# A change to a kernel

A Trainium2 kernel in raw Bass. Each change is traced through the code before it is run; then its result is given, and at the end why.

## The inputs

From the reference program:

~~~python
D_MODEL = 1024
BATCH = 1
SEQ = 512
DEPTH = 1
D_MIX = D_MODEL
ATTN_WIDTH = D_MIX // 2
HEAD_DIM = 64
N_HEADS = ATTN_WIDTH // HEAD_DIM
CONV_WIDTH = D_MIX - ATTN_WIDTH
CONV_GROUPS = CONV_WIDTH // HEAD_DIM
CONV_K = 31
D_IN = 3 * ATTN_WIDTH + N_HEADS + 2 * CONV_WIDTH
D_FF = int(math.ceil((8 * D_MODEL / 3) / 256) * 256)
Q_BLOCK = 128
N_MOD = 6
EPS = 1e-6
DEPTH_2 = 2
N_A_LAYERS = DEPTH_2 // 2
N_B_LAYERS = DEPTH_2 - N_A_LAYERS
M_EXPAND = 2
M_D_INNER = M_EXPAND * D_MODEL
M_HEADDIM = 64
M_HEADS = M_D_INNER // M_HEADDIM
M_GROUPS = 4
M_D_STATE = 128
M_D_CONV = 4
M_CHUNK = 128
M_CONV_DIM = M_D_INNER + 2 * M_GROUPS * M_D_STATE
M_IN_DIM = 2 * M_D_INNER + 2 * M_GROUPS * M_D_STATE + M_HEADS
SB_HEAD_DIM = 64
SB_HEADS = D_MODEL // SB_HEAD_DIM
SB_WIDTH = SB_HEADS * SB_HEAD_DIM
SB_BLOCK = 128
_drawn_inputs = setup_inputs
def setup_inputs(seed=0):
    out = dict(first_inputs(seed))
    for name, value in second_inputs(seed + 1).items():
        if name != "x":
            out[name + "_2"] = value
    return out
def setup_inputs(seed=0):
    import zlib
    import numpy as np
    out = dict(_drawn_inputs(seed))
    spreads = {}
    factors = {'conv_b': 8.0,
     'conv_ln_g': 3.706,
     'conv_ln_b': 8.0,
     'mix_pre_g': 2.847,
     'mix_post_g': 3.576,
     'ffn_pre_g': 2.721,
     'ffn_post_g': 4.053,
     'ada_b': 3.491,
     'ada_b_2': 4.789,
     'norm_g_2': 2.669,
     'm_conv_b_2': 8.0,
     'm_d_2': 11.914,
     'm_norm_g_2': 4.145,
     'kv_ada_b_2': 8.0,
     'kv_norm_g_2': 8.0}
    for name, (base, spread) in spreads.items():
        noise = np.random.default_rng([zlib.crc32(name.encode()), seed]).standard_normal(out[name].shape)
        drawn = base * np.exp(spread * noise) if base else spread * noise
        out[name] = __import__('jax').numpy.asarray(drawn.astype(out[name].dtype))
    for name, factor in factors.items():
        out[name] = (out[name] * factor).astype(out[name].dtype)
    return out
~~~

## The kernel

This version passes the check below. Parts that the changes do not touch are left out, as marked.

~~~python
from contextlib import ExitStack
import numpy as np
import concourse.bass as bass
from concourse import mybir
F32 = mybir.dt.float32
F32R = mybir.dt.float32r
ALU = mybir.AluOpType
ACT = mybir.ActivationFunctionType
AX = mybir.AxisListType
P = 128
S = 512
TB = S // P
D = 1024
KT = D // P
EPS = 1e-6
NEG = -1.0e30
AW = D // 2
HD = 64
H1 = AW // HD
CT = AW // P
CK = 31
DFF = 2816
FT = DFF // P
MI = 2 * D
MT = MI // P
MH = MI // HD
MG = 4
MN = 128
XT = (MI + 2 * MG * MN) // P
MK = 4
H2 = D // HD
SEGS = [("conv", CT), ("q1", AW // 256), ("k1", AW // 256), ("v1", AW // 256), ("wo", KT // 2),
        ("ffn_in", FT), ("ffn_out", FT // 2), ("xbc", XT // 2), ("z", MT // 2), ("m_out", MT // 2),
        ("k2", KT // 2), ("v2", KT // 2), ("q2", KT // 2), ("z2", KT // 2), ("sb_out", KT // 2)]
FIRST = {}
NPAN = 0
for _name, _n in SEGS:
    FIRST[_name] = NPAN
    NPAN += _n
COUNT = dict(SEGS)
MOD = dict(sh1=0, sc1=8, g1=16, sh2=24, sc2=32, g2=40, msh=48, msc=56, mg=64, kvsh=72, kvsc=80, ssh=88,
           ssc=96, sg=104)
NMOD = 112
NADA = NMOD // 2
ADA_C2 = 24
ADA_FIRST = 10
ADA_OWN = 8
VEC = {}
NVEC = 0
for _name, _n in [("c", KT), ("c2", KT), ("ada_b", NMOD), ("mix_pre", KT), ("mix_post", KT), ("ffn_pre", KT),
                  ("ffn_post", KT), ("conv_w", CT * CK), ("conv_b", CT), ("ln_g", CT), ("ln_b", CT),
                  ("norm2", 2 * KT), ("mconv_w", XT * MK), ("mconv_b", XT), ("m_norm", MT), ("m_d", MT),
                  ("kv_norm", KT), ("final", KT), ("b_f", 1), ("dt_bias", 1), ("a_log", 1)]:
    VEC[_name] = (NVEC, _n)
    NVEC += _n
CST = dict(ident=0, upper=1, neg_after=2, neg_from=3, ones=4)
def at(c, i):
    return c + 2 * i
def pairs(e, n, body):
    if n // 2 >= 2:
        with e.Fori(0, n // 2) as i:
            for u in range(2):
                body(i, u)
    else:
        for i in range(n // 2):
            for u in range(2):
                body(i, u)
    if n % 2:
        body(n // 2, 0)
def build(nc, x_in, panels, ada, vecs, cst, w_f, w_dt, x_kept, ac_rows, out):
    ctx = ExitStack()
    with ctx:
        def sem(name):
            return ctx.enter_context(nc.semaphore(name))
        def sbuf(scope, name, shape, dt=F32):
            return scope.enter_context(nc.sbuf_tensor(name, shape, dt))
# ... lines 77 to 81 left out
        hhi = sbuf(ctx, "hhi", [P, KT, S], F32R)
        hlo = sbuf(ctx, "hlo", [P, KT, S], F32R)
# ... lines 84 to 86 left out
        ada_raw = sbuf(ctx, "ada_raw", [P, 2, KT, 256])
# ... lines 88 to 91 left out
        cs = sbuf(ctx, "cs", [P, 2, KT])
# ... lines 93 to 95 left out
        ps = ctx.enter_context(nc.psum_tensor("ps", [P, 8, S], F32))
        MODB = 4
        ident = consts[:, CST["ident"], :]
        ones = consts[:, CST["ones"], :]
        ident_r = exact[:, CST["ident"], :]
        def v(name, i=None, n=None):
            a, w = VEC[name]
            if i is None:
                return vec[:, a:a + w]
            return vec[:, a + i:a + i + (n or 1)]
# ... lines 106 to 110 left out
        panels_used = sem("panels_used")
        pair_free = [sem("pair_free0"), sem("pair_free1")]
        ada_landed = [sem("ada_landed0"), sem("ada_landed1")]
# ... lines 114 to 116 left out
        acc_ready = sem("acc_ready")
        mod_done = sem("mod_done")
# ... lines 119 to 125 left out
        def load_panel(e, c, i):
            if c + (0 if isinstance(i, int) else 0) >= 2 or not isinstance(i, int):
                e.wait_ge(lo_split, at(c - 1, i))
            e.dma_start(raw[:, c % 2, :, :].rearrange("p t n -> p (t n)"),
                        panels[at(c, i)]).then_inc(w_landed[c % 2], 16)
        def load_ada(e, c, i):
            if c >= ADA_OWN + 2:
                e.wait_ge(acc_ready, at(c - 1, i))
            e.dma_start(ada_raw[:, c % 2, :, :].rearrange("p k n -> p (k n)"),
                        ada[at(c, i)]).then_inc(ada_landed[c % 2], 16)
        def split_hi(e, c, i):
            e.wait_ge(w_landed[c % 2], (c // 2 + i + 1) * 16)
            if c >= 2 or not isinstance(i, int):
                e.wait_ge(panels_used, at(c - 1, i))
            e.activation(whi[:, c % 2, :, :], raw[:, c % 2, :, :], ACT.Copy).then_inc(hi_split, 1)
        def split_lo(e, c, i):
            e.wait_ge(hi_split, at(c + 1, i))
            e.tensor_tensor(wlo[:, c % 2, :, :], raw[:, c % 2, :, :], whi[:, c % 2, :, :].bitcast(F32),
                            ALU.subtract).then_inc(lo_split, 1)
        def ada_reduce(e, c, i, sums=None):
            e.wait_ge(ada_landed[c % 2], (c // 2 + i + 1 - ADA_OWN // 2) * 16)
            which = 0 if c < ADA_C2 else 1
            e.tensor_tensor(ada_raw[:, c % 2, :, :], ada_raw[:, c % 2, :, :],
                            cs[:, which, :].unsqueeze(2).to_broadcast([P, KT, 256]),
                            ALU.mult).then_inc(ada_mul, 1)
            for width, before, done in ((4, ada_mul, ada_add), (2, ada_add, ada_add2), (1, ada_add2, acc_ready)):
                e.wait_ge(before, at(c + 1 - ADA_FIRST, i))
                if width == 1 and sums is None:
                    e.wait_ge(mod_done, at(c - 1, i))
                part = ada_raw[:, c % 2, 0:width, :]
                e.tensor_tensor((ada_acc[:, c % 2, :] if sums is None else sums).unsqueeze(1) if width == 1 else part, part,
                                ada_raw[:, c % 2, width:2 * width, :], ALU.add).then_inc(done, 1)
        def ada_columns(e, c, i):
            e.wait_ge(acc_ready, at(c + 1, i))
            for b in range(2):
                col = c * 2 + i * 4 + b
# ... lines 162 to 167 stand in the diff
            e.tensor_tensor(mod[:, lo:hi], ps[:, bank, lo:hi], v("ada_b")[:, lo:hi], ALU.add).then_inc(mod_read, 1)
        PASSES = ((whi, 0), (whi, 1), (wlo, 0))
        def in_panel(e, c, qc, i, src, by_token):
            e.wait_ge(lo_split, at(c + 1, i))
            e.wait_ge(pair_free[qc % 2], qc // 2 + 1 + i)
            for b in range(TB if by_token else 2):
                for k in range(KT):
                    for n, (w, part) in enumerate(PASSES):
                        flags = dict(start=(k == 0 and n == 0), stop=(k == KT - 1 and n == 2))
                        if by_token:
                            o = ps[:, 2 * (qc % 2) + b // 2, (b % 2) * 256:(b % 2) * 256 + 256]
                            mm = e.matmul(o, src[part][:, k, b * P:(b + 1) * P],
                                          w[:, c % 2, 2 * k:2 * k + 2, :], **flags)
                        else:
                            mm = e.matmul(ps[:, 2 * (qc % 2) + b, :], w[:, c % 2, 2 * k + b, :],
                                          src[part][:, k, :], **flags)
            mm.then_inc(panels_used, 1)
        def out_projection(e, name, parts, ready=None):
            c0, n = FIRST[name], COUNT[name]
            per = n // len(parts)
            def panel(c, i, src, k0, first, last):
                e.wait_ge(lo_split, at(c + 1, i))
# ... lines 190 to 197 left out
                mm.then_inc(panels_used, 1)
            for s, src in enumerate(parts):
                lo = 1 if s == 0 else 0
                hi = per - 1 if s == len(parts) - 1 else per
# ... lines 202 to 218 left out
        def stream(e, name, *, load=False, hi=False, lo=False, keep_last=0):
            c0, n = FIRST[name], COUNT[name]
            def step(i, u):
                if load:
                    load_panel(e, c0 + u + 4, i)
                if hi:
                    split_hi(e, c0 + u + 2, i)
                if lo:
                    split_lo(e, c0 + u + 2, i)
            ahead = 4 if load else 2
            whole = min(n, NPAN - ahead - c0)
            if whole == n:
                pairs(e, n - keep_last, step)
            else:
                for k in range(whole):
                    step(k // 2, k % 2)
        def out_block(name, parts):
            with nc.Block() as block:
                @block.sync
                def _(sp):
                    stream(sp, name, load=True, keep_last=1)
                @block.scalar
                def _(act):
                    act.activation(warm[:], ones[:, 0:1], ACT.Sqrt)
                    stream(act, name, hi=True, keep_last=1)
                @block.vector
                def _(dve):
                    stream(dve, name, lo=True, keep_last=1)
                @block.tensor
                def _(pe):
                    out_projection(pe, name, parts)
# ... lines 250 to 252 left out
        warm = sbuf(ctx, "warm", [P, 1])
        ORDER = [7, 6, 0, 1, 2, 3, 4, 5]
        def boundary(post, gate, targets, final=False, mods=None, room=None, panel=None, count=1, split=True,
# ... lines 256 to 263 left out
            with ExitStack() as tmp:
# ... lines 265 to 274 left out
                with nc.Block() as block:
                    if split and panel:
                        @block.sync
                        def _(sp):
                            load_panel(sp, panel[0] + 3, 0)
# ... lines 280 to 301 left out
                    def _(pe):
                        for s in norms:
# ... lines 304 to 310 left out
                            for j in range(KT):
                                pe.wait_ge(*n_("sq_ready", (KT if s and normed else 0) + j + 1))
                                pe.matmul(ps[:, bank, :], ones, sq[:, j % 3, :], start=j == 0,
                                          stop=j == KT - 1).then_inc(N["ss_used"], 1)
                            if late and s == 0:
                                a0, a1, sums = late
                                pe.wait_ge(*n_("std_ready", 1))
                                pe.wait_ge(acc_ready, a1)
# ... lines 319 to 325 stand in the diff
                            c, qc = panel
                            pe.wait_ge(pair_free[qc % 2], qc // 2 + 1)
                            pe.wait_ge(lo_split, c + 1)
# ... lines 329 to 339 left out
                            mm.then_inc(panels_used, 1)
                            for r in range(1, count):
                                in_panel(pe, c + r, qc + r, 0, (thi, tlo), False)
                    @block.vector
                    def _(dve):
                        if mods:
                            read_mod(dve, *mods)
                            dve.wait_ge(mod_read, read_counts[mods])
                        if normed:
                            dve.tensor_tensor(coef[:, 0, :], v(post), m(gate), ALU.mult).then_inc(N["coef_ready"], 1)
                        def target_coefs():
                            for t, (gain, sc, sh, thi, tlo) in enumerate(targets):
                                dve.scalar_tensor_tensor(out=coef[:, 1 + t, :], in0=m(sc), scalar=1.0, in1=gain,
                                                         op0=ALU.add, op1=ALU.mult).then_inc(N["coef_ready"], 1)
# ... lines 354 to 396 left out
                        for t, (gain, sc, sh, thi, tlo) in enumerate(targets):
                            if not t:
                                dve.wait_ge(*n_("coef_ready", normed + nt))
                            def lo(k):
                                n = t * KT + k
                                dve.wait_ge(*n_("hi_ready", n + 1))
                                dve.scalar_tensor_tensor(out=tlo[:, k, :], in0=h0[:, k % 2, :],
                                                         scalar=m(sh)[:, k:k + 1], in1=thi[:, k, :].bitcast(F32),
                                                         op0=ALU.add, op1=ALU.subtract).then_inc(N["lo_ready"], 1)
# ... lines 406 to 415 left out
                    if normed:
                        @block.gpsimd
                        def _(pool):
                            for j in range(0, KT, 2):
                                k = ORDER[j]
                                pool.wait_ge(*n_("scaled", j + 1))
                                pool.tensor_tensor(x[:, k, :], x[:, k, :], y[:, k, :],
                                                   ALU.add).then_inc(N["x_new0"], 1)
                    if final:
                        @block.sync
                        def _(sp):
                            for k in range(KT):
                                sp.wait_ge(*n_("out_ready", k + 1))
                                sp.dma_start(out[k], y[:, k, :]).then_inc(N["out_stored"], 16)
                            sp.wait_ge(N["out_stored"], 16 * KT)
            for name, n in (("y_kept", normed), ("sq_ready", KT * len(norms)), ("ss_used", KT * len(norms)),
                            ("std_ready", len(norms)), ("rs_ready", len(norms)), ("scaled", KT * normed), ("x_new0", KT // 2 * fresh),
# ... lines 433 to 439 stand in the diff
            dve.wait_ge(ws_ready, base + 2)
            dve.tensor_copy(whi_s[:, :, 0:n], raw_s[:, :, 0:n]).then_inc(ws_ready, 1)
            dve.wait_ge(ws_ready, base + 3)
            dve.tensor_tensor(wlo_s[:, :, 0:n], raw_s[:, :, 0:n], whi_s[:, :, 0:n].bitcast(F32),
                              ALU.subtract).then_inc(ws_ready, 1)
        def small_projection(pe, whi_s, wlo_s, ready):
            pe.wait_ge(ws_ready, ready)
            for k in range(KT):
                for n, (w, part) in enumerate(((whi_s, hhi), (whi_s, hlo), (wlo_s, hhi))):
# ... lines 449 to 483 left out
        with ExitStack() as seg:
# ... lines 485 to 519 left out
                def _(act):
                    act.wait_ge(setup, 32)
                    act.activation(cs[:].rearrange("p a b -> p (a b)"), vec[:, 0:2 * KT],
                                   ACT.Silu).then_inc(ada_chain, 1)
                    act.activation(exact[:], consts[:, 0:4, :], ACT.Copy)
                    act.wait_ge(x_landed, 16)
                    for k in range(KT):
                        if k >= 3:
                            act.wait_ge(xss, k - 2)
                        act.activation(xsq[:, k % 3, :], x[:, k, :], ACT.Square).then_inc(xsq_ready, 1)
                    act.wait_ge(xss, KT)
                    act.wait_ge(pair_free[0], 1)
                    act.activation(rs0[:], ps[:, 0, :], ACT.Sqrt, bias=eps[:, 0:1], scale=1.0 / D).then_inc(x_std, 1)
                    split_hi(act, 0, 0)
                    split_hi(act, 1, 0)
                @block.gpsimd
                def _(pool):
                    pool.wait_ge(ada_chain, 1)
                    for c in range(ADA_FIRST):
                        if BY[c] == "P":
                            pool.wait_ge(*landed(c))
                            pool.tensor_tensor(landing(c), landing(c),
                                               cs[:, 0, :].unsqueeze(2).to_broadcast([P, KT, 256]),
                                               ALU.mult).then_inc(first_mul, 1)
# ... lines 544 to 599 left out
            boundary("none", None, [(v("mix_pre"), "sc1", "sh1", hhi, hlo)], mods=(0, ADA_FIRST),
                     panel=(0, 0), split=False, given=rs0[:])
        with ExitStack() as kept:
            macc = sbuf(kept, "macc", [P, 8, 256])
            with ExitStack() as seg:
# ... lines 605 to 615 left out
                sel = sbuf(seg, "sel", [P, H1], F32R)
# ... lines 617 to 622 left out
                ncum = lsq[0:H1, 2, :]
# ... lines 624 to 628 left out
                A = {k: sem("a1_" + k) for k in ("tap", "sel", "lf", "nc_hi", "nc", "qkhi", "hfree",
# ... lines 630 to 633 left out
                a0, w0 = ADA_FIRST, FIRST["wo"]
                DENSE = 7
                scale = HD ** -0.5
                units = [divmod(n, TB) for n in range(NU)]
                PLACE = {4: 4, 5: 6, 6: 8, 7: 5, 8: 7, 9: 9}
# ... lines 639 to 646 stand in the diff
                    j = min(at_hand, key=lambda j: ((j, left[j] - 1) in TAPS[-1:], left[j]))
                    TAPS.append((j, left[j]))
                    left[j] += 1
                TAP_NO = {jt: n for n, jt in enumerate(TAPS)}
                def conv_taps(dve, n0, n1):
                    for n in range(n0, min(n1, len(TAPS))):
                        j, tap = TAPS[n]
                        w = v("conv_w", j * CK + tap)
                        src = u[:, j, tap:tap + S]
                        if tap == 0:
                            dve.tensor_scalar(cv[:, j, :], src, w, v("conv_b", j), ALU.mult,
                                              ALU.add).then_inc(A["tap"], 1)
                        else:
                            dve.wait_ge(A["tap"], TAP_NO[j, tap - 1] + 1)
                            dve.scalar_tensor_tensor(out=cv[:, j, :], in0=src, scalar=w, in1=cv[:, j, :],
                                                     op0=ALU.mult, op1=ALU.add).then_inc(A["tap"], 1)
                with nc.Block() as block:
                    @block.sync
                    def _(sp):
                        sp.dma_start(wf_raw[:].rearrange("p k n -> p (k n)"), w_f).then_inc(small_landed, 16)
                        order = ["w4", "a12", "w5", "a13", "w6", "w7", "w8", "w9", "w10", "w11", "w12", "a14", "w13", "a15",
                                 "a16", "a17", "a18", "w14", "a19", "a20", "w15", "a21", "w16"]
                        for kind, j in ((one[0], int(one[1:])) for one in order):
                            if kind == "a":
                                load_ada(sp, j, 0)
                            else:
                                sp.wait_ge(lo_split, j - 1)
                                sp.dma_start(raw[:, j % 2, :, :].rearrange("p t n -> p (t n)"),
# ... lines 675 to 683 stand in the diff
                    def _(pe):
                        for c in range(1, DENSE):
# ... lines 686 to 693 stand in the diff
                            nw = max(nk, 2 * P)
                            if n == 0:
                                pe.wait_ge(pair_free[0], 4)
                                pe.wait_ge(pair_free[1], 4)
                                pe.wait_ge(A["nc"], 2)
                                pe.wait_ge(A["sel"], 3)
# ... lines 700 to 743 left out
                        def project(m):
# ... lines 745 to 765 left out
                            if r == KT - 1:
                                mm.then_inc(A["half"], 1)
                                if b == 1:
                                    pe.sem_inc(panels_used, 1)
# ... lines 770 to 776 left out
                        def mean():
                            pe.wait_ge(A["tap"], len(TAPS))
                            pe.wait_ge(mod_read, read_counts[(10, 12)])
                            for j in range(CT):
                                mm = pe.matmul(ps[:, 4, :], ones, cv[:, j, :], start=j == 0, stop=j == CT - 1)
                            mm.then_inc(A["mean"], 1)
                        def variance():
                            pe.wait_ge(A["centred"], CT)
                            for j in range(CT):
                                pe.wait_ge(A["sq"], j + 1)
                                mm = pe.matmul(ps[:, 4, :], ones, lsq[:, j, :], start=j == 0, stop=j == CT - 1)
# ... lines 788 to 793 stand in the diff
                                for _ in range(half):
                                    project(m)
                                    m += 1
# ... lines 797 to 838 left out
                    def _(act):
                        for s in range(DENSE):
                            pair = s % 2
# ... lines 842 to 912 left out
                        act.activation(lrs[:], ps[:, 4, :], ACT.Sqrt, bias=eps[:, 0:1], scale=1.0 / AW).then_inc(A["std"], 1)
                        split_hi(act, w0 + 2, 0)
                        act.wait_ge(panels_used, 10)
                        for j in range(CT):
                            act.wait_ge(A["scaled"], j + 1)
                            act.activation(lsq[:, j, :], cv[:, j, :], ACT.Silu, bias=v("ln_b", j)).then_inc(A["silu"], 1)
                            act.wait_ge(A["silu"], j + 1)
                            act.activation(hhi[:, CT + j, :], lsq[:, j, :], ACT.Copy).then_inc(A["chi"], 1)
                        act.activation(warm[:], ones[:, 0:1], ACT.Sqrt)
                        for r in range(3, 5):
                            split_hi(act, w0 + r, 0)
                    @block.vector
# ... lines 925 to 935 stand in the diff
                        for s in range(DENSE):
                            pair = s % 2
                            bank = ps[:, 2 * pair:2 * pair + 2, :]
                            if s < 4:
                                dve.wait_ge(sg_ready, s + 1)
                                ins = dve.tensor_tensor(u[:, s, CK - 1:], ps[:, 2 * pair, :], sg[:, pair, :], ALU.mult)
                                ins.then_inc(pair_free[pair], 1)
                                dve.wait_ge(pair_free[pair], s // 2 + 2)
                                if s == 0:
                                    dve.wait_ge(pad_ready, 1)
                            elif s == 4:
                                dve.wait_ge(A["qkhi"], 1)
                                dve.scalar_tensor_tensor(out=qlo[:, 0:2, :], in0=bank, scalar=scale,
                                                         in1=qhi[:, 0:2, :].bitcast(F32), op0=ALU.mult,
                                                         op1=ALU.subtract).then_inc(pair_free[pair], 1)
                            elif s == 5:
                                dve.wait_ge(A["qkhi"], 2)
                                dve.tensor_tensor(klo[:, 0:2, :], bank, khi[:, 0:2, :].bitcast(F32),
                                                  ALU.subtract).then_inc(pair_free[pair], 1)
# ... lines 955 to 994 left out
                        for n in range(NU + 4):
# ... lines 996 to 1011 left out
                            if n == NU:
                                dve.wait_ge(A["mean"], 1)
                                for j in range(CT):
                                    dve.scalar_tensor_tensor(out=cv[:, j, :], in0=ps[:, 4, :], scalar=-1.0 / AW,
                                                             in1=cv[:, j, :], op0=ALU.mult,
                                                             op1=ALU.add).then_inc(A["centred"], 1)
                        assert done_taps >= len(TAPS)
# ... lines 1019 to 1024 left out
                        split_lo(dve, w0 + 2, 0)
                        for j in range(CT):
                            dve.wait_ge(A["chi"], j + 1)
                            dve.tensor_tensor(hlo[:, CT + j, :], lsq[:, j, :], hhi[:, CT + j, :].bitcast(F32),
                                              ALU.subtract).then_inc(A["clo"], 1)
                        for r in range(3, 5):
                            split_lo(dve, w0 + r, 0)
# ... lines 1032 to 1088 stand in the diff
            assert MH * TB == P
            dtq = sbuf(seg, "dtq", [P, P])
            acq = sbuf(seg, "acq", [P, P])
            state = sbuf(seg, "state", [P, MG, MI // MG])
            dt_seq = sem("dt_seq")
            rows_stored = sem("rows_stored")
# ... lines 1095 to 1101 stand in the diff
                wd_lo = sbuf(tmp, "wd_lo", [P, KT, P], F32R)
                dtt = sbuf(tmp, "dtt", [P, 4, P])
                one_row = sbuf(tmp, "one_row2", [P, P])
# ... lines 1105 to 1107 left out
                xs_ready = sem("xs_ready")
                with nc.Block() as block:
                    @block.sync
# ... lines 1111 to 1127 stand in the diff
                        def step(i, r):
                            pair = (q0 + r) % 2
                            act.wait_ge(panels_used, at(c0 + r + 1, i))
                            for b in range(2):
# ... lines 1132 to 1134 left out
                                act.activation(xbc[:, bass.ds(t, 1), :], ps[:, 2 * pair + b, :], ACT.Identity,
                                               bias=vec[:, bass.ds(bc, 1)],
                                               scale=vec[:, bass.ds(wc, 1)]).then_inc(tap0, 1)
                            split_hi(act, c0 + r + 2, i)
                            act.wait_ge(taps, 6 * r + 6 + i * 12)
                            for half in (1, 0):
                                both = xbc[:, bass.ds(2 * r + i * 4, 2), half * 256:half * 256 + 256]
                                act.activation(both, both, ACT.Silu).then_inc(xs_ready, 1)
                        pairs(act, 4, step)
# ... lines 1144 to 1146 left out
                    def _(dve):
# ... lines 1148 to 1150 left out
                        def step(i, r):
                            pair = (q0 + r) % 2
                            for s in range(1, MK):
                                for b in range(2):
# ... lines 1155 to 1160 left out
                                    ins = dve.scalar_tensor_tensor(
                                        out=xbc[:, bass.ds(t, 1), s:S], in0=ps[:, 2 * pair + b, 0:S - s],
                                        scalar=vec[:, bass.ds(wc, 1)], in1=xbc[:, bass.ds(t, 1), s:S],
                                        op0=ALU.mult, op1=ALU.add)
                                    ins.then_inc(taps, 1)
                            dve.wait_ge(taps, 6 * r + 6 + i * 12)
                            dve.sem_inc(pair_free[pair], 1)
                            split_lo(dve, c0 + r + 2, i)
                        pairs(dve, 4, step)
# ... lines 1170 to 1172 left out
                        dve.tensor_tensor(dtq[:], dtt[:, 2, :], dtt[:, 1, :], ALU.add).then_inc(dt_seq, 1)
                        dve.tensor_scalar(aneg[:, 1:2], aneg[:, 0:1], -1.0, None, ALU.mult).then_inc(dt_seq, 1)
                        dve.wait_ge(dt_seq, 4)
                        dve.tensor_scalar(dtt[:, 3, :], dtq[:], aneg[:, 1:2], None, ALU.mult).then_inc(dt_seq, 1)
                        dve.wait_ge(dt_seq, 5)
# ... lines 1178 to 1194 stand in the diff
            NN = TB * NB
            c0, q0, cm = FIRST["z"], 44, FIRST["m_out"]
            IN_LAYING = [4, 4, 4, 0]
# ... lines 1198 to 1220 left out
            def lo_part(dve, g):
                for t in range(4 * g, 4 * g + 4):
                    hi, lo = hi_lo(t)
                    dve.wait_ge(G["hi"], t + 1)
                    dve.tensor_tensor(lo, xbc[:, t, :], hi.bitcast(F32), ALU.subtract).then_inc(G["lo"], 1)
# ... lines 1226 to 1229 left out
            with ExitStack() as tmp:
# ... lines 1231 to 1251 left out
                with nc.Block() as block:
# ... lines 1253 to 1271 left out
                    def _(pe):
# ... lines 1273 to 1361 left out
                        def m_panel(k):
# ... lines 1363 to 1368 left out
                            for j in range(4):
                                parts = hi_lo(4 * g + j)
# ... lines 1371 to 1384 left out
                    def _(act):
# ... lines 1386 to 1389 left out
                        def take_z(p):
                            pair = (q0 + p) % 2
# ... lines 1392 to 1457 left out
                    def _(pool):
                        for n in range(NN):
                            c, b = n // NB, n % NB
                            pool.wait_ge(M["dec"], n + 1)
                            pool.wait_ge(M["cbm"], c + 1)
                            pool.tensor_tensor(dec[:, n % 2, :, :], dec[:, n % 2, :, :],
                                               cb[:, b // 2, :].unsqueeze(1).to_broadcast([P, HB, P]),
                                               ALU.mult).then_inc(M["mat"], 1)
# ... lines 1466 to 1556 left out
        with ExitStack() as seg:
# ... lines 1558 to 1569 left out
            c0, q0 = FIRST["k2"], 52
# ... lines 1571 to 1590 left out
            with nc.Block() as block:
                @block.sync
                def _(sp):
                    for r in range(2):
                        load_ada(sp, NADA - 2 + r, 0)
                    for j in range(4, 6):
                        sp.wait_ge(lo_split, c0 + j - 1)
                        sp.dma_start(raw[:, (c0 + j) % 2, :, :].rearrange("p t n -> p (t n)"),
                                     panels[place(j)]).then_inc(w_landed[(c0 + j) % 2], 16)
                    sp.dma_start(x_kept, x[:]).then_inc(x_stored, 16)
                    for j in range(6, 20):
                        sp.wait_ge(lo_split, c0 + j - 1)
                        sp.dma_start(raw[:, (c0 + j) % 2, :, :].rearrange("p t n -> p (t n)"),
                                     panels[place(j)]).then_inc(w_landed[(c0 + j) % 2], 16)
                    sp.wait_ge(B["t_done"], NU)
                    sp.wait_ge(B["olo"], KT)
                    sp.dma_start(x[:], x_kept).then_inc(x_back, 16)
                @block.gpsimd
                def _(pool):
                    for r in range(2):
                        ada_reduce(pool, NADA - 2 + r, 0)
                    for n in range(NU):
                        nk = (n % TB + 1) * P
                        pool.wait_ge(B["rest"], n + 1)
                        pool.tensor_tensor(sig[:, n % 3, :, 0:nk], sig[:, n % 3, :, 0:nk],
                                           rest[:, n % 2, :, S - nk + 1:S + 1], ALU.mult).then_inc(B["am"], 1)
                @block.tensor
                def _(pe):
# ... lines 1619 to 1667 left out
                    def project(n, kt):
                        mh, r = divmod(n, STEPS)
                        name, i, b, c = half_of(mh)
                        if r == 0 and kt == 0:
                            if b == 0:
                                pe.wait_ge(lo_split, c + 1)
                            if mh >= 2:
                                before, ib, _, _ = half_of(mh - 2)
# ... lines 1676 to 1749 left out
                def _(act):
                    for j in range(9):
                        pair = (q0 + j) % 2
# ... lines 1753 to 1809 left out
                def _(dve):
                    dve.memset(zero[:], 0.0).then_inc(B["zero"], 1)
                    dve.memset(rest[:, :, :, S:S + 1], 1.0).then_inc(B["zero"], 1)
                    for j in range(9):
                        pair = (q0 + j) % 2
# ... lines 1815 to 1892 left out
def kernel(**inputs):
# ... lines 1894 to 1916 left out
    vectors = dict(
# ... lines 1918 to 1921 left out
        norm2=_tiles(g["norm_g_2"]),
# ... lines 1923 to 1949 left out
~~~

## The check

Each version is built for the chip and then run in the instruction-level simulator with its race detector on. The run must end, and the outputs must be finite and agree with the reference within bounds. A version can fail by a data race, a semaphore race, a deadlock, NaN or inf, wrong values, a read of memory that it has not written, or a refusal by the build. The simulator fills memory that was never written with NaN and refuses most reads of bytes that still belong to an earlier tile.

## Change 1, to the kernel above

~~~diff
--- before.py
+++ after.py
@@ -162,6 +162,15 @@
                 mm = e.matmul(ps[:, MODB, col:col + 1] if isinstance(i, int) else ps[:, MODB, bass.ds(col, 1)],
                               ada_acc[:, c % 2, b * P:(b + 1) * P], ones[:, 0:1], start=True, stop=True)
             mm.then_inc(mod_done, 1)
+        def ada_direct(e, c):
+            e.wait_ge(ada_landed[c % 2], (c // 2 + 1 - ADA_OWN // 2) * 16)
+            which = 0 if c < ADA_C2 else 1
+            for b in range(2):
+                for k in range(KT):
+                    mm = e.matmul(ps[:, MODB, 2 * c + b:2 * c + b + 1], ada_raw[:, c % 2, k, b * P:(b + 1) * P],
+                                  cs[:, which, k:k + 1], start=k == 0, stop=k == KT - 1)
+            mm.then_inc(mod_done, 1)
+            e.sem_inc(acc_ready, 1)
         def read_mod(e, a0, a1, bank=MODB):
             e.wait_ge(mod_done, a1)
             lo, hi = 2 * a0, 2 * a1
@@ -319,7 +328,7 @@
                                 for a in range(a0, a1):
                                     for b in range(2):
                                         mm = pe.matmul(ps[:, 7, 2 * a + b:2 * a + b + 1],
-                                                       sums[:, a - a0, b * P:(b + 1) * P], ones[:, 0:1], start=True,
+                                                       sums(a)[:, b * P:(b + 1) * P], ones[:, 0:1], start=True,
                                                        stop=True)
                                     mm.then_inc(mod_done, 1)
                         if panel:
@@ -433,7 +442,7 @@
                             ("x_new1", KT // 2 * fresh), ("h0_ready", KT * nt), ("hi_ready", KT * nt),
                             ("lo_ready", KT * nt), ("coef_ready", nt + normed)):
                 done[name] += n
-        read_counts = {(0, ADA_FIRST): 1, (10, 12): 2, (12, 20): 3, (20, 42): 4, (42, 54): 5, (54, 56): 6}
+        read_counts = {(0, ADA_FIRST): 1, (10, 12): 2, (12, 20): 3, (20, 41): 4, (41, 54): 5, (54, 56): 6}
         def split_small(dve, whi_s, wlo_s, raw_s, n, base):
             for w in (whi_s, wlo_s):
                 dve.memset(w[:].bitcast(F32), 0.0).then_inc(ws_ready, 1)
@@ -639,8 +648,8 @@
                 HALVES = (("q", 7, 0), ("k", 8, 0), ("q", 7, 1), ("k", 8, 1), ("v", 9, 0), ("v", 9, 1))
                 PIECES = [4] * 8 + [5, 5, 6] + [0] * (NU - 11)
                 HALF_AT = {2: 0, 4: 1, 6: 2, 8: 3, 10: 4, 11: 5}
-                DENSE_TAPS = [10, 10, 10, 8, 4, 9, 10]
-                UNIT_TAPS = [4, 5] * 4 + [6] * 3 + [3] * 3 + [0] * 2
+                DENSE_TAPS = [11, 11, 11, 9, 5, 10, 11]
+                UNIT_TAPS = [4, 5] * 4 + [5] * 4 + [0] * 4
                 TAPS, left = [], {j: 0 for j in range(CT)}
                 for n in range(CT * CK):
                     at_hand = [j for j in left if left[j] < CK and n >= sum(DENSE_TAPS[:j])]
@@ -675,9 +684,12 @@
                                              panels[PLACE.get(j, j)]).then_inc(w_landed[j % 2], 16)
                     @block.gpsimd
                     def _(pool):
-                        for r in range(2):
-                            ada_reduce(pool, a0 + r, 0)
-                        pool.wait_ge(A["tap"], len(TAPS) - 16)
+                        pool.tensor_tensor(sel[:], ident[:, 0:H1], ident[:, 32:32 + H1], ALU.add).then_inc(A["sel"], 1)
+                        for r in (2, 3):
+                            pool.wait_ge(A["sel"], r - 1)
+                            pool.tensor_tensor(sel[:], sel[:].bitcast(F32), ident[:, 32 * r:32 * r + H1],
+                                               ALU.add).then_inc(A["sel"], 1)
+                        pool.wait_ge(A["tap"], len(TAPS))
                         for r in range(2, 10):
                             ada_reduce(pool, a0 + r, 0, macc[:, r - 2, :])
                     @block.tensor
@@ -686,8 +698,6 @@
                             in_panel(pe, c, c, 0, (hhi, hlo), c == 6)
                             if c == 2:
                                 small_projection(pe, wf_hi, wf_lo, 4)
-                            if c in (3, 4):
-                                ada_columns(pe, a0 + c - 3, 0)
                         def logits(n):
                             t, qb = units[n]
                             nk = (qb + 1) * P
@@ -788,6 +798,8 @@
                             mm.then_inc(A["var"], 1)
                         m = 0
                         for n in range(NU + 3):
+                            if n < 2:
+                                ada_direct(pe, a0 + n)
                             if n < NU:
                                 logits(n)
                                 half = (PIECES[n] + 1) // 2
@@ -925,11 +937,6 @@
                     def _(dve):
                         dve.memset(u[:, :, 0:CK - 1], 0.0).then_inc(pad_ready, 1)
                         dve.memset(ncx[:].bitcast(F32), 0.0).then_inc(pad_ready, 1)
-                        dve.tensor_tensor(sel[:], ident[:, 0:H1], ident[:, 32:32 + H1], ALU.add).then_inc(A["sel"], 1)
-                        for r in (2, 3):
-                            dve.wait_ge(A["sel"], r - 1)
-                            dve.tensor_tensor(sel[:], sel[:].bitcast(F32), ident[:, 32 * r:32 * r + H1],
-                                              ALU.add).then_inc(A["sel"], 1)
                         dve.wait_ge(small_landed, 16)
                         split_small(dve, wf_hi, wf_lo, wf_raw, H1, 0)
                         done_taps = 0
@@ -1032,57 +1039,85 @@
                         dve.sem_inc(pair_free[0], 1)
                         dve.sem_inc(pair_free[1], 2)
             boundary("mix_post", "g1", [(v("ffn_pre"), "sc2", "sh2", hhi, hlo)], panel=(FIRST["ffn_in"], 10),
-                     late=(12, 20, macc))
-        with ExitStack() as seg:
-            fhi = sbuf(seg, "fhi", [P, FT, S], F32R)
-            flo = sbuf(seg, "flo", [P, FT, S], F32R)
-            fg = sbuf(seg, "fg", [P, 2, S])
-            g_ready = sem("g_ready")
-            prod_ready = sem("prod_ready")
-            fhi_ready = sem("fhi_ready")
-            flo_ready = sem("flo_ready")
-            c0, q0, a0 = FIRST["ffn_in"], 10, 20
-            parts = [(0, ADA_C2 - a0), (ADA_C2 - a0, FT)]
-            with nc.Block() as block:
-                @block.sync
-                def _(sp):
-                    pairs(sp, FT, lambda i, r: (load_panel(sp, c0 + r + 4, i), load_ada(sp, a0 + r + 2, i)))
-                @block.gpsimd
-                def _(pool):
-                    for lo, hi in parts:
-                        pairs(pool, hi - lo, lambda i, r, lo=lo: ada_reduce(pool, a0 + lo + r, i))
-                @block.scalar
-                def _(act):
-                    def step(i, r):
-                        pair = (q0 + r) % 2
-                        act.wait_ge(panels_used, at(c0 + r + 1, i))
-                        act.activation(fg[:, pair, :], ps[:, 2 * pair, :], ACT.Silu).then_inc(g_ready, 1)
-                        split_hi(act, c0 + r + 2, i)
-                    pairs(act, FT, step)
-                @block.vector
-                def _(dve):
-                    def step(i, r):
-                        pair = (q0 + r) % 2
-                        t = r + i * 2
-                        dve.wait_ge(g_ready, at(r + 1, i))
-                        dve.tensor_tensor(fg[:, pair, :], ps[:, 2 * pair + 1, :], fg[:, pair, :],
-                                          ALU.mult).then_inc(prod_ready, 1)
-                        dve.wait_ge(prod_ready, at(r + 1, i))
-                        dve.tensor_copy(fhi[:, bass.ds(t, 1), :], fg[:, pair, :]).then_inc(fhi_ready, 1)
-                        dve.wait_ge(fhi_ready, at(r + 1, i))
-                        dve.tensor_tensor(flo[:, bass.ds(t, 1), :], fg[:, pair, :],
-                                          fhi[:, bass.ds(t, 1), :].bitcast(F32),
-                                          ALU.subtract).then_inc(pair_free[pair], 1)
-                        split_lo(dve, c0 + r + 2, i)
-                    pairs(dve, FT, step)
-                    read_mod(dve, 20, 42)
-                @block.tensor
-                def _(pe):
-                    pairs(pe, FT - 1, lambda i, r: (in_panel(pe, c0 + 1 + r, q0 + 1 + r, i, (hhi, hlo), False),
-                                                    ada_columns(pe, a0 + r, i)))
-                    ada_columns(pe, a0 + FT - 1, 0)
-            out_block("ffn_out", [(fhi, flo)])
-        boundary("ffn_post", "g2", [(v("norm2", 0, KT), "msc", "msh", hhi, hlo)], panel=(FIRST["xbc"], 32))
+                     late=(12, 20, lambda a: macc[:, a - 12, :]))
+        with ExitStack() as kept:
+            macc2 = sbuf(kept, "macc2", [P, 9, 256])
+            fg = sbuf(kept, "fg", [P, 2, S])
+            def sums(a):
+                if a < 50:
+                    return macc2[:, a - 41, :]
+                return fg[:, (a - 50) // 2, (a % 2) * 256:(a % 2) * 256 + 256]
+            with ExitStack() as seg:
+                fhi = sbuf(seg, "fhi", [P, FT, S], F32R)
+                flo = sbuf(seg, "flo", [P, FT, S], F32R)
+                g_ready = sem("g_ready")
+                prod_ready = sem("prod_ready")
+                fhi_ready = sem("fhi_ready")
+                flo_ready = sem("flo_ready")
+                c0, q0, a0 = FIRST["ffn_in"], 10, 20
+                parts = [(0, ADA_C2 - a0), (ADA_C2 - a0, FT - 1)]
+                with nc.Block() as block:
+                    @block.sync
+                    def _(sp):
+                        pairs(sp, FT - 1, lambda i, r: (load_panel(sp, c0 + r + 4, i), load_ada(sp, a0 + r + 2, i)))
+                        load_panel(sp, c0 + 5, (FT - 2) // 2)
+                    @block.gpsimd
+                    def _(pool):
+                        for lo, hi in parts:
+                            pairs(pool, hi - lo, lambda i, r, lo=lo: ada_reduce(pool, a0 + lo + r, i))
+                    @block.scalar
+                    def _(act):
+                        def step(i, r):
+                            pair = (q0 + r) % 2
+                            act.wait_ge(panels_used, at(c0 + r + 1, i))
+                            act.activation(fg[:, pair, :], ps[:, 2 * pair, :], ACT.Silu).then_inc(g_ready, 1)
+                            split_hi(act, c0 + r + 2, i)
+                        pairs(act, FT, step)
+                    @block.vector
+                    def _(dve):
+                        def step(i, r):
+                            pair = (q0 + r) % 2
+                            t = r + i * 2
+                            dve.wait_ge(g_ready, at(r + 1, i))
+                            dve.tensor_tensor(fg[:, pair, :], ps[:, 2 * pair + 1, :], fg[:, pair, :],
+                                              ALU.mult).then_inc(prod_ready, 1)
+                            dve.wait_ge(prod_ready, at(r + 1, i))
+                            dve.tensor_copy(fhi[:, bass.ds(t, 1), :], fg[:, pair, :]).then_inc(fhi_ready, 1)
+                            dve.wait_ge(fhi_ready, at(r + 1, i))
+                            dve.tensor_tensor(flo[:, bass.ds(t, 1), :], fg[:, pair, :],
+                                              fhi[:, bass.ds(t, 1), :].bitcast(F32),
+                                              ALU.subtract).then_inc(pair_free[pair], 1)
+                            split_lo(dve, c0 + r + 2, i)
+                        pairs(dve, FT, step)
+                        read_mod(dve, 20, 41)
+                    @block.tensor
+                    def _(pe):
+                        pairs(pe, FT - 1, lambda i, r: (in_panel(pe, c0 + 1 + r, q0 + 1 + r, i, (hhi, hlo), False),
+                                                        ada_columns(pe, a0 + r, i)))
+                c0 = FIRST["ffn_out"]
+                with nc.Block() as block:
+                    @block.sync
+                    def _(sp):
+                        for k in range(COUNT["ffn_out"] - 1):
+                            load_panel(sp, c0 + k + 4, 0)
+                            load_ada(sp, 43 + k, 0)
+                        load_ada(sp, 53, 0)
+                    @block.gpsimd
+                    def _(pool):
+                        for a in range(41, 54):
+                            ada_reduce(pool, a, 0, sums(a))
+                    @block.scalar
+                    def _(act):
+                        act.activation(warm[:], ones[:, 0:1], ACT.Sqrt)
+                        stream(act, "ffn_out", hi=True, keep_last=1)
+                    @block.vector
+                    def _(dve):
+                        stream(dve, "ffn_out", lo=True, keep_last=1)
+                    @block.tensor
+                    def _(pe):
+                        out_projection(pe, "ffn_out", [(fhi, flo)])
+            boundary("ffn_post", "g2", [(v("norm2", 0, KT), "msc", "msh", hhi, hlo)], panel=(FIRST["xbc"], 32),
+                     late=(41, 54, sums))
         with ExitStack() as seg:
             xbc, _, y2lo = shared_sbuf(seg, ("xbc", [P, XT, S], F32),
                                        [("y_place", [P, MT, S], F32), ("y2lo", [P, XT - MT, S], F32R)])
@@ -1095,7 +1130,7 @@
             x_stored = sem("x_stored")
             x_back = sem("x_back")
             G = {k: sem("g_" + k) for k in ("z", "gated", "sq", "ss", "std", "rs", "scaled", "hi", "lo")}
-            c0, q0, a0 = FIRST["xbc"], 32, 42
+            c0, q0 = FIRST["xbc"], 32
             with ExitStack() as tmp:
                 wd_raw = sbuf(tmp, "wd_raw", [P, KT, MH])
                 wd_hi = sbuf(tmp, "wd_hi", [P, KT, P], F32R)
@@ -1111,17 +1146,11 @@
                     def _(sp):
                         sp.dma_start(wd_raw[:].rearrange("p k n -> p (k n)"), w_dt).then_inc(small_landed, 16)
                         sp.dma_start(x_kept, x[:]).then_inc(x_stored, 16)
-                        pairs(sp, XT // 2 - 2, lambda i, r: (load_panel(sp, c0 + r + 4, i),
-                                                             load_ada(sp, a0 + r + 2, i)))
-                        for r in range(2):
-                            load_panel(sp, c0 + r + 4, XT // 4 - 1)
+                        pairs(sp, XT // 2, lambda i, r: load_panel(sp, c0 + r + 4, i))
                         sp.wait_ge(dt_seq, 6)
                         for c in range(TB):
                             sp.dma_start(ac_rows[:, c * P:(c + 1) * P],
                                          acq[c * MH:(c + 1) * MH, :]).then_inc(rows_stored, 16)
-                    @block.gpsimd
-                    def _(pool):
-                        pairs(pool, XT // 2, lambda i, r: ada_reduce(pool, a0 + r, i))
                     @block.scalar
                     def _(act):
                         act.activation(aneg[:, 0:1], v("a_log"), ACT.Exp).then_inc(dt_seq, 1)
@@ -1178,17 +1207,14 @@
                         dve.tensor_tensor_scan(acq[:], one_row[:], dtt[:, 3, :], 0.0, ALU.mult,
                                                ALU.add).then_inc(dt_seq, 1)
                         pairs(dve, XT // 2 - 4, lambda i, r: step(i, r + 4))
-                        read_mod(dve, 42, 54)
                     @block.tensor
                     def _(pe):
                         def step(i, r):
                             in_panel(pe, c0 + 1 + r, q0 + 1 + r, i, (hhi, hlo), False)
-                            ada_columns(pe, a0 + r, i)
                         step(0, 0)
                         step(0, 1)
                         small_projection(pe, wd_hi, wd_lo, 8)
                         pairs(pe, XT // 2 - 3, lambda i, r: step(i, 2 + r))
-                        ada_columns(pe, a0 + XT // 2 - 1, 0)
             GH = MH // MG
             HB = 4
             NB = MH // HB
~~~

### Trace

1. The diff in order.
 - New `ada_direct(e, c)`: the tensor engine reads `ada_raw[:, c % 2]` and `cs`, writes bank 4 columns 2c and 2c+1, and adds 1 to `mod_done` and 1 to `acc_ready`.
 - The late part of `boundary`: `sums(a)` becomes a call.
 - `read_counts`: the split moves from 42 to 41.
 - `DENSE_TAPS` and `UNIT_TAPS` are redistributed.
 - Pool in the attention block: `ada_reduce` of 10 and 11 goes, the `sel` additions arrive, and the tap wait becomes `len(TAPS)`.
 - PE dense loop: `ada_columns(10)` and `(11)` go. Unit loop: `ada_direct(pe, a0 + n)` is added for n = 0, 1.
 - DVE: the `sel` additions go.
 - FFN: `macc2` and a longer-lived `fg`; ada panels 41..53 are reduced in the ffn_out block, and the boundary takes them late.
 - xbc: ada loads, reductions, columns and `read_mod` go; `pairs(sp, XT // 2, ...)` loads only weights.

2. Tap counts. The new dense sum is 11+11+11+9+5+10+11 = 68. The units give 4·9 + 4·5 = 56. The total is 124 = 4·31 = `CT * CK`. The old lists give 61 + 36 + 18 + 9 = 124. The count agrees.

3. The value of `acc_ready` on entry to the attention block. `ada_reduce(c)` adds one per panel, and the removed `ada_columns(pe, 10, 0)` waited for `at(c + 1, i)` = 11. The late part waits for `acc_ready` ≥ a1 = 20 after panels 12..19. So the semaphore counts finished panels, and it stands at 10 once the first ten are done. Panel 10 takes it to 11.

4. Who makes that increment now? Before, Pool did `ada_reduce(pool, a0 + r, 0)` at the start of the block, with no need of later weight panels. That call is removed. Pool's next reduction is panel 12, which waits for every tap and then for `ada_landed[0]` ≥ (6+1-4)·16 = 48, that is, for ada panel 12 itself. The only other source of 11 is `ada_direct(pe, 10)`, issued at n = 0 of the unit loop.

5. Where does PE stand before n = 0? It first runs `for c in range(1, DENSE): in_panel(pe, c, c, 0, ...)` for c = 1..6. `in_panel` starts with `e.wait_ge(lo_split, at(c + 1, i))`: c = 5 needs 6 and c = 6 needs 7. The unit loop follows in the program of the same engine.

6. Do the loads for panels 5 and 6 arrive independently? The sync queue's `order` is untouched by any hunk: `"w4", "a12", "w5", "a13", "w6", ...`. By trips:
 - w4: waits for `lo_split` ≥ 3, then issues its DMA.
 - a12: `load_ada(sp, 12, 0)`. Since 12 ≥ `ADA_OWN + 2` = 10, it runs `e.wait_ge(acc_ready, at(11, 0))`, so 11 is needed.
 - w5: stands behind a12 on the same sequencer.
 - a13 needs 12, and w6 stands behind that.

 The wait is executed by the issuing sequencer, so nothing behind it is issued. This is an order of issue, not of completion.

7. Could weight panel 5 have been loaded elsewhere? `split_hi(c=5)` waits for `w_landed[1]` ≥ (2+0+1)·16 = 48, three loads of the odd slot: panels 1, 3 and 5. The printed list contains w5 once, guarded by `lo_split` ≥ 4 because panel 3 occupies that slot. The setup loads are left out, but a load of panel 5 there would have to overwrite panel 3's bytes, and `PLACE` maps 5 to 6 only in this block. `split_lo(5)` waits for `hi_split` 6, so `lo_split` cannot reach 6 without w5.

8. The cycle:
 - SP at a12 waits for `acc_ready` 11.
 - `acc_ready` 11 comes from PE's `ada_direct(10)`.
 - PE stands at `in_panel(5)`, waiting for `lo_split` 6.
 - `lo_split` 6 needs `split_lo(5)`, which needs `split_hi(5)`, which needs w5 landed.
 - w5 stands behind a12 on SP.

 No line in the printed code breaks it. Pool cannot help: after the `sel` additions it waits for all 124 taps, of which DVE makes only 68 in its dense loop, and that loop itself stalls at `split_lo(5)`, which needs w5. Timing does not matter.

9. The old code at the same point: Pool reduces 10 with a10 already loaded. The third fold of panel 10 waits for `mod_done` 9, already met. `acc_ready` becomes 11 with no PE dense progress, and a12 proceeds. Panel 11 waits for `mod_done` 10, met after setup, so a13 also proceeds. That independence is what the removed calls carried.

10. `ada_direct` itself. Its first wait is (5+1-4)·16 = 32 for c = 10 and the same for c = 11, on separate slot semaphores. Operands are fp32 [128,128] against fp32 [128,1] from SBUF, with output in PSUM, which is legal. `e.sem_inc(acc_ready, 1)` follows the matmul as a separate instruction. The Trainium skill's PSUM page states that an increment on a trailing sequencer instruction is not a completion signal for the matmul. The a12 DMA would overwrite `ada_raw[:, 0]` on that signal, so a race is possible there. Whether `sem_inc` drains cannot be read here, and the point is reached only past step 8.

11. `sel` on Pool. Its three additions chain on `A["sel"]` at 1 and 2, and PE waits for 3 before n = 0. Inputs and output are in SBUF. DVE's removed waits were placed for this chain. Closed.

12. FFN accounting. Panels 20..40 are 4 + 17 = 21 reductions, with 21 `ada_columns`, so `mod_done` is 41 and `read_mod(20, 41)` matches. SP loads ada 22..42 and weights +4..+24, then `load_panel(sp, c0 + 5, 10)`, which is +25, the last of 22. In the next block ada 43..52 load in the loop and 53 after it; 43 waits for `acc_ready` 42, which comes from reducing 41. The sums use `macc2` 0..8 for 41..49 and four halves of `fg` for 50..53. `fg` is last read by DVE in the preceding block. The late part waits for `acc_ready` 54. The counts hold.

13. xbc. Removing the ada work leaves 12 `load_panel` calls, as before (10 + 2). The final segment loads 54 and 55 after `acc_ready` 53 and 54, already met. The space for `macc2` (9 KiB a partition) plus `fg` (4 KiB) over the boundary cannot be totalled, as other allocations are left out.

14. Weighing. The cycle in step 8 occurs on every schedule, in the attention block, before `ada_direct` ever executes. The possible race of step 10 and any space question past it rank below. The forecast is that the kernel stops with SP at a12 and PE at the fifth dense panel.

Verdict before the run: it deadlocks (chance of passing: 3 in 100).

### Result

The version deadlocked.

~~~text
DeadlockException: Deadlock detected!
simulate(): machine quiescent with 17 timeline(s) still parked — deadlock:
  core 0 I-1792: parked on SemWait { wait: SyncWait { sync_type: semaphore, id: 101, ant_name: Some("w_landed1"), wait_mode: sem_ge_imm, wait_value: Some(48), wait_reg: None }, receive_overhead_ns: 4 }
  core 0 I-2129: parked on SemWait { wait: SyncWait { sync_type: semaphore, id: 102, ant_name: Some("hi_split"), wait_mode: sem_ge_imm, wait_value: Some(6), wait_reg: None }, receive_overhead_ns: 7 }
  core 0 I-427: parked on SemWait { wait: SyncWait { sync_type: semaphore, id: 112, ant_name: Some("acc_ready"), wait_mode: sem_ge_imm, wait_value: Some(11), wait_reg: None }, receive_overhead_ns: 0 }
[cut]
~~~

## Trying a fix

Step 8 found this: the parked waits are `w_landed1` 48 and `hi_split` 6 of panel 5's split, and `acc_ready` 11 of a12. Repair: move a12 and a13 behind w10; for step 10, have `ada_direct` await its own `mod_done`. The message is cut.

~~~diff
--- before.py
+++ after.py
@@ -171,4 +171,5 @@
                                   cs[:, which, k:k + 1], start=k == 0, stop=k == KT - 1)
             mm.then_inc(mod_done, 1)
+            e.wait_ge(mod_done, c + 1)
             e.sem_inc(acc_ready, 1)
         def read_mod(e, a0, a1, bank=MODB):
@@ -674,5 +675,5 @@
                     def _(sp):
                         sp.dma_start(wf_raw[:].rearrange("p k n -> p (k n)"), w_f).then_inc(small_landed, 16)
-                        order = ["w4", "a12", "w5", "a13", "w6", "w7", "w8", "w9", "w10", "w11", "w12", "a14", "w13", "a15",
+                        order = ["w4", "w5", "w6", "w7", "w8", "w9", "w10", "a12", "a13", "w11", "w12", "a14", "w13", "a15",
                                  "a16", "a17", "a18", "w14", "a19", "a20", "w15", "a21", "w16"]
                         for kind, j in ((one[0], int(one[1:])) for one in order):
~~~

Weight loads 5 to 10 no longer stand behind `acc_ready`. PE can finish the dense loop and has weights 7 and 8 for units 0 to 3, so 11 and 12 arrive. `mod_done` 11 and 12 count the direct products before the slot is released. The build got as far as simulation, so space is settled. The main risk is a left-out `read_mod` or bank 4 use placed before unit 1, which would stall or race. Chance of passing: 77 in 100.

The patched version deadlocked.

~~~text
DeadlockException: Deadlock detected!
simulate(): machine quiescent with 19 timeline(s) still parked — deadlock:
  core 0 I-1724: parked on SemWait { wait: SyncWait { sync_type: semaphore, id: 103, ant_name: Some("lo_split"), wait_mode: sem_ge_imm, wait_value: Some(14), wait_reg: None }, receive_overhead_ns: 12 }
  core 0 I-2032: parked on SemWait { wait: SyncWait { sync_type: semaphore, id: 101, ant_name: Some("w_landed1"), wait_mode: sem_ge_imm, wait_value: Some(112), wait_reg: None }, receive_overhead_ns: 4 }
  core 0 I-2487: parked on SemWait { wait: SyncWait { sync_type: semaphore, id: 102, ant_name: Some("hi_split"), wait_mode: sem_ge_imm, wait_value: Some(14), wait_reg: None }, receive_overhead_ns: 7 }
  core 0 I-2489: parked on DeviceAcquire { device: Engine { engine: DVE, component: WAIT_STAGE }, role: OTHER, parts: DeviceParts { mask: 65535, mode: 0 } }
[cut]
~~~

### A second try, on top of the first

The first fault is gone: `lo_split` now gets past panel 6, and a second fault that it hid shows. Everything printed waits for panel 13: PE for `lo_split` 14, `split_hi` for `w_landed1` 112 = (6+1)·16, `split_lo` for `hi_split` 14. The message is cut before SP and Pool. In `order`, w13 stands behind a14, which needs `acc_ready` 13, Pool's reduction of panel 12. DVE's splits of 13 follow its taps, so the tap wait is met. But `ada_reduce` waits at its first fold for `ada_mul` ≥ 12+1-10 = 3. The change removed the reductions of 10 and 11, so the multiply of 12 makes only 1. `ada_add` and `ada_add2` are short by the same two. A repair can count from panel 12; the shared wait line covers all three and every later panel.

~~~diff
--- before.py
+++ after.py
@@ -150,5 +150,5 @@
                             ALU.mult).then_inc(ada_mul, 1)
             for width, before, done in ((4, ada_mul, ada_add), (2, ada_add, ada_add2), (1, ada_add2, acc_ready)):
-                e.wait_ge(before, at(c + 1 - ADA_FIRST, i))
+                e.wait_ge(before, at(c - 1 - ADA_FIRST, i))
                 if width == 1 and sums is None:
                     e.wait_ge(mod_done, at(c - 1, i))
~~~

Panel 12 now waits for 1, panel 20 for 9 and panel 54 for 43, each the number of reductions from panel 12 on, so every fold follows its own predecessor. `acc_ready` 13 releases a14 and then w13. All printed calls of `ada_reduce` start at 12 or later. `ada_landed`, `acc_ready` and `mod_done` still count panels 10 and 11 and stay as they are. The remaining risk is the untested FFN path and its late part. Chance of passing: 85 in 100.

The patched version passed the check.

The run confirms both repairs together (not run on a chip). They cure the two waits; a12 gives up being issued ahead of weights 5 to 10, and a13 ahead of weights 6 to 10. The `mod_done` wait in `ada_direct` was tested alone by no run. The second cause's "Everything printed waits for panel 13" is too wide: I-2489 is parked on a DVE engine acquire that names no panel.

## Why change 1 failed

Two rules decide the case. By the code and the first message, a queue's blocked wait holds back all that follows it, even loads that its own signal depends on; before the change Pool raised that signal without needing the later weights. By the code, and by the pass of the last patch, which changes only that threshold (the second message is cut before Pool's own wait), a threshold that counts from a fixed panel must lose the panels no longer counted, unless something else supplies their increments, as `ada_direct` does for `acc_ready`; for `ada_mul`, `ada_add` and `ada_add2` Pool's first two reductions had supplied them. Neither wait can be satisfied, so a chip would hang as well (not run).

The trace in hindsight. The forecast was right, by the reported cause; step 8 decided it. Step 12 is false: "The counts hold." With 10 and 11 no longer reduced, `ada_mul` could reach only 9 after panel 20's multiply, while the wait asked for 20+1-10 = 11. Steps 4 and 9 name the removed reductions without this count. Step 10's doubt is closed in the patched version by `e.wait_ge(mod_done, c + 1)`, which the last matmul of each call raises; whether the race would have shown without it, and whether `sem_inc` drains, stays unsettled. Step 13's space doubt is settled: the failing version was built and simulated. Step 7 leans on left-out setup loads, and I-1792 at 48 confirms it.

To carry over. When a change moves a semaphore's increment to another engine or later in its program, check each queue that waits on it for anything the new producer needs behind that wait, and recount every other semaphore that the removed calls also incremented.
